# A change to a kernel

A Trainium2 kernel in Tile. Each change is traced through the code before it is run; then its result is given, and at the end why.

## The inputs

From the reference program:

~~~python
D_MODEL = 1024
BATCH = 1
SEQ = 256
DEPTH = 2
H_A = 8
D_A = 64
H_I = 4
D_I = 64
TOPK_MAX = 256
H_B = 4
D_B = 64
D_FF = 2816
CONV_W = 3
PLE_DIM = 256
ROPE_THETA = 10000.0
Q_BLOCK = 128
EPS = 1e-6
W_A = H_A * D_A
W_B = H_B * 2 * D_B
N_IN = W_A + D_A + D_A + H_I * D_I + D_I + H_I + 2 * (H_B * 2 * D_B) + W_B + 2 * D_MODEL
kernel_name = 'hybrid_dsa_diffattn_convffn_ple'
_drawn_inputs = setup_inputs
def setup_inputs(seed: int = 0) -> dict:
    key = jax.random.key(seed)
    ks = jax.random.split(key, 24)
    f32 = jnp.float32
    def nrm(k, shape, scale):
        return jax.random.normal(k, shape, f32) * scale
    def gain(k, shape):
        return 1.0 + 0.05 * jax.random.normal(k, shape, f32)
    return {
        'x': nrm(ks[0], (BATCH, SEQ, D_MODEL), 1.0),
        'p': nrm(ks[1], (DEPTH, BATCH, SEQ, PLE_DIM), 1.0),
        'g_mix_norm': gain(ks[2], (DEPTH, D_MODEL)),
        'w_in': nrm(ks[3], (DEPTH, D_MODEL, N_IN), D_MODEL ** -0.5),
        'g_qa': gain(ks[4], (DEPTH, D_A)),
        'g_ka': gain(ks[5], (DEPTH, D_A)),
        'g_qb': gain(ks[6], (DEPTH, D_B)),
        'g_kb': gain(ks[7], (DEPTH, D_B)),
        'lam_q1': nrm(ks[8], (DEPTH, D_B), 0.1),
        'lam_k1': nrm(ks[9], (DEPTH, D_B), 0.1),
        'lam_q2': nrm(ks[10], (DEPTH, D_B), 0.1),
        'lam_k2': nrm(ks[11], (DEPTH, D_B), 0.1),
        'g_subln': gain(ks[12], (DEPTH, 2 * D_B)),
        'w_branch_a': nrm(ks[13], (DEPTH, W_A, D_MODEL), W_A ** -0.5),
        'w_branch_b': nrm(ks[14], (DEPTH, W_B, D_MODEL), W_B ** -0.5),
        'w_out': nrm(ks[15], (DEPTH, D_MODEL, D_MODEL), D_MODEL ** -0.5),
        'g_ffn_norm': gain(ks[16], (DEPTH, D_MODEL)),
        'w_up': nrm(ks[17], (DEPTH, D_MODEL, 2 * D_FF), D_MODEL ** -0.5),
        'conv_w': nrm(ks[18], (DEPTH, CONV_W, 2 * D_FF), CONV_W ** -0.5),
        'conv_b': nrm(ks[19], (DEPTH, 2 * D_FF), 0.02),
        'w_down': nrm(ks[20], (DEPTH, D_FF, D_MODEL), D_FF ** -0.5),
        'g_ple_norm': gain(ks[21], (DEPTH, D_MODEL)),
        'w_ple_gate': nrm(ks[22], (DEPTH, D_MODEL, D_MODEL), D_MODEL ** -0.5),
        'w_ple_proj': nrm(ks[23], (DEPTH, PLE_DIM, D_MODEL), PLE_DIM ** -0.5),
    }
def setup_inputs(seed=0):
    import zlib
    import numpy as np
    out = dict(_drawn_inputs(seed))
    spreads = {}
    factors = {'g_qa': 6.04,
     'g_ka': 5.461,
     'lam_q1': 3.551,
     'lam_k2': 3.165,
     'conv_b': 2.766,
     'g_ple_norm': 4.495}
    for name, (base, spread) in spreads.items():
        noise = np.random.default_rng([zlib.crc32(name.encode()), seed]).standard_normal(out[name].shape)
        drawn = base * np.exp(spread * noise) if base else spread * noise
        out[name] = __import__('jax').numpy.asarray(drawn.astype(out[name].dtype))
    for name, factor in factors.items():
        out[name] = (out[name] * factor).astype(out[name].dtype)
    return out
~~~

## The kernel

This version passes the check below. Parts that the changes do not touch are left out, as marked.

~~~python
import math
from contextlib import ExitStack
import concourse.bass as bass
import concourse.tile as tile
from concourse import mybir
from concourse.masks import make_identity
from concourse._compat import with_exitstack
F32 = mybir.dt.float32
F32R = mybir.dt.float32r
BF16 = mybir.dt.bfloat16
AF = mybir.ActivationFunctionType
ALU = mybir.AluOpType
AX = mybir.AxisListType
PSUM = bass.MemoryType.PSUM
P = 128
L = 256
D = 1024
DEPTH = 2
DFF = 2816
NF = DFF // P
KD = D // P
TOPK = 64
EPS = 1e-6
NEG = -1.0e30
SENT = -3.0e38
SENT_T = -2.0e38
C_IDX, C_QB, C_KB, C_VB, C_QA, C_G, C_BR, C_OUT, C_PP, C_UP, C_DN, C_PG = (
    0, 4, 8, 12, 16, 20, 36, 44, 52, 54, 98, 120)
NCHUNK = 128
CW = 1024
RAWS, SPLITS, AHEAD = 5, 7, 5
NALL = DEPTH * NCHUNK
N_IDX = 452
NBLK = 18
N_WARM = (7, 2)
HALF = [slice(0, 512), slice(512, D)]
LIMIT_US = 3.5
LAG_US = 0.25
SIDE_US = 2
P_TOPK = 2
MA, MB = 0.9, 0.9
EXP_US = (1.75, 2.2)
BANK_US = 0.9
ORDER_A = [(0, 1), (1, 1), (0, 0), (1, 0)]
ORDER_B = [(0, 1), (0, 0), (1, 1), (1, 0)]
TAIL_K = 4
T_AT = 1
BEHIND_US = 2
MORE = (1, 2)
TAB_US = 1.8
MID_N = 3
MID_0 = 2
MID_M = 2
MID_P = 2
POOL_0 = 6
NONE = (0.0, 0.0, 0.0)
class Room:
    def __init__(self, n):
        self.n = n
class Side:
    def __init__(self):
        self.threads = []
        self.pe = self.dve = self.act = self.exp = 0.0
        self.free, self.taken = [0.0] * 4, 0
    def room(self, n):
        return all(self.free[(self.taken + j) % 4] <= self.pe for j in range(n))
    def spawn(self, gen, prio=1):
        self.threads.append([prio, gen, 0.0, 0])
        self.threads.sort(key=lambda t: t[0])
    def work(self, pe=0.0, dve=0.0, act=0.0):
        self.pe += pe
        if dve:
            self.dve = max(self.dve, self.pe) + dve
        if act:
            self.act = max(self.act, self.pe) + act
    def tick(self):
        start = self.pe
        for t in list(self.threads):
# ... lines 79 to 105 left out
            if dve or act:
                t[2] = end + LAG_US
    def until(self, done):
        while not done():
            assert self.threads
            self.tick()
            self.pe += 0.5
@with_exitstack
def decoder_kernel(ctx: ExitStack, tc: tile.TileContext, x, pT, ws, fc, tb, gf, rope, out):
    nc = tc.nc
    const = ctx.enter_context(tc.tile_pool(name="const", bufs=1))
    wpool = ctx.enter_context(tc.tile_pool(name="wpool", bufs=1))
    blk = ctx.enter_context(tc.tile_pool(name="blk", bufs=NBLK))
    sm = ctx.enter_context(tc.tile_pool(name="sm", bufs=2))
    T2 = dict(tag="t2", bufs=10)
    ps_acc = ctx.enter_context(tc.tile_pool(name="ps_acc", bufs=4, space=PSUM))
    ps_tp = ctx.enter_context(tc.tile_pool(name="ps_tp", bufs=4, space=PSUM))
    ctx.enter_context(tc.manual_schedule())
    side = Side()
    h = const.tile([P, 2, D], F32, name="h")
    xv = x.rearrange("(i p) d -> p i d", p=P)
    fcs = [const.tile([P, 193], F32, name=f"fc{l}") for l in range(DEPTH)]
    nc.scalar.dma_start(fcs[0][:, 0:16], fc[0][:, 0:16])
    warm = sm.tile([P, 1024], BF16, name="warm", **T2)
    nc.vector.memset(warm, 0.0)
    mhalf = const.tile([P, 8], F32, name="mhalf")
    nc.vector.memset(mhalf, -0.5)
    nc.scalar.activation(sm.tile([P, 8], F32, name="pw", bufs=4), mhalf, AF.Copy)
    ident = const.tile([P, P], F32, name="ident")
    make_identity(nc, ident)
    wps = ps_acc.tile([P, 512], F32, name="acc")
    def warm_up(n):
        for _ in range(n):
            nc.tensor.matmul(wps, warm[:, :P], warm[:, :512], start=True, stop=True)
# ... lines 140 to 142 left out
    def on_pool(c):
        return C_UP + POOL_0 <= c < C_DN
    def dma_next(step=CW):
        l, c = divmod(nx["dma"], NCHUNK)
        raw = wpool.tile([P, CW], F32, name="raw", bufs=RAWS)
        for a in range(0, CW, step):
            nc.sync.dma_start(raw[:, a:a + step], ws[l, c][:, a:a + step])
        raws[nx["dma"]] = raw
        nx["dma"] += 1
    def split_hi():
        raw = raws[nx["hi"]]
        wh = wpool.tile([P, CW], F32R, name="wh", bufs=SPLITS)
        wl = wpool.tile([P, CW], F32R, name="wl", bufs=SPLITS)
        parts[nx["hi"]] = (wh, wl)
        nc.scalar.activation(wh, raw, AF.Copy)
        side.work(act=0.95)
        nx["hi"] += 1
    def split_lo():
        raw = raws.pop(nx["lo"])
        wh, wl = parts[nx["lo"]]
# ... lines 163 to 173 left out
    def split_piece(a, n):
        if a == 0:
            parts[nx["hi"]] = (wpool.tile([P, CW], F32R, name="wh", bufs=SPLITS),
                               wpool.tile([P, CW], F32R, name="wl", bufs=SPLITS))
        raw, (wh, wl) = raws[nx["hi"]], parts[nx["hi"]]
        nc.scalar.activation(wh[:, a:a + n], raw[:, a:a + n], AF.Copy)
        nc.vector.tensor_sub(wl[:, a:a + n], raw[:, a:a + n], wh[:, a:a + n].bitcast(F32))
        if a + n == CW:
            raws.pop(nx["lo"])
            nx["hi"] += 1
            nx["lo"] += 1
            dma_next()
    def prepare(n_lo, n_hi):
        while nx["lo"] < min(n_lo, NALL):
            if nx["hi"] == nx["lo"]:
                split_hi()
            split_lo()
        while nx["hi"] < min(n_hi, NALL):
            split_hi()
    def chunk(l, c):
        nx["cur"] = nx["held"] = idx = l * NCHUNK + c
        prepare(idx + 1, idx + 1)
        return parts.pop(idx)
    def tick():
        side.tick()
        if nx["cur"] >= 2:
            n = min(nx["lo"] + 2, nx["cur"] + AHEAD, nx["held"] + SPLITS - 1)
            prepare(n, n + 1)
    def stream(l, c0, n=512):
        cur = {}
        def w(q):
            c, r = divmod(q, 2)
            if c not in cur:
                cur[c] = chunk(l, c0 + c)
            wh, wl = cur[c]
            return wh[:, r * 512:r * 512 + n], wl[:, r * 512:r * 512 + n]
        return w
# ... lines 211 to 214 left out
    tbs = [sm.tile([P, 512], F32, name=f"tbl{l}", **T2) for l in range(1)]
    rp = const.tile([P, 2, 2, 64], F32, name="rp")
    def load_tables():
        nc.sync.dma_start(rp, rope)
        nc.sync.dma_start(tbs[0], tb[0])
        nc.sync.dma_start(fcs[0][:, 16:], fc[0][:, 16:])
        nc.sync.dma_start(fcs[1], fc[1])
# ... lines 222 to 225 left out
    cm = const.tile([P, L], F32, name="cm")
# ... lines 227 to 229 left out
    identb = const.tile([P, P], BF16, name="identb")
    nc.gpsimd.tensor_copy(identb, ident)
    cmb = const.tile([P, P], BF16, name="cmb")
    nc.gpsimd.tensor_copy(cmb, cm[:, P:])
    def rpow(dst, src, mul, add):
        n = src.shape[-1]
        t = sm.tile([P, 8], F32, name="pw", bufs=4)
        nc.gpsimd.tensor_scalar(t[:, :n], src, mul, add, op0=ALU.mult, op1=ALU.add)
        nc.gpsimd.tensor_tensor(dst, t[:, :n], mhalf[:, :n], op=ALU.pow)
    def sq_half(ss, hf, tiles=(0, 1)):
        for i in tiles:
            junk = sm.tile([P, 512], F32, name="junk", **T2)
            nc.scalar.activation(junk, h[:, i, HALF[hf]], AF.Square, scale=1.0 / 32, accum_out=ss[hf][:, i:i + 1])
    def new_ss():
        return [sm.tile([P, 2], F32, name=f"ss{a}") for a in range(2)]
    def rstd(ss, c=slice(0, 2)):
        rs = sm.tile([P, 2], F32, name="rstd", bufs=2)[:, c]
        t = sm.tile([P, 2], F32, name="sst", bufs=2)[:, c]
        nc.gpsimd.tensor_scalar(t, ss[0][:, c], 1.0, EPS, op0=ALU.mult, op1=ALU.add)
        nc.gpsimd.tensor_tensor(t, t, ss[1][:, c], op=ALU.add)
        nc.gpsimd.tensor_tensor(rs, t, mhalf[:, c], op=ALU.pow)
        return rs
    def b4(name, dt=F32):
        return blk.tile([P, 4, L], dt, tag="blk", name=name)
    def tp(shape):
        side.free[side.taken % 4] = side.pe + BANK_US
        side.taken += 1
        return ps_tp.tile(shape, F32, name="tp")
    class HL:
        def __init__(self, name, n=KD):
            self.t = [b4(name, F32R).rearrange("p (k a) t -> p k a t", a=2) for _ in range(n // 2)]
        def hi(self, k):
            return self.t[k // 2][:, k % 2, 0, :]
        def lo(self, k):
            return self.t[k // 2][:, k % 2, 1, :]
        def pair(self, k):
            return self.t[k // 2][:, k % 2, :, :]
        def two(self, k, cols=slice(0, L)):
            return (self.t[k // 2][:, :, a, cols] for a in range(2))
    def split_T2(srcs, hf, k0, scale, x, between=None):
        hi, lo = x.two(4 * hf + k0)
        n = 1 if callable(scale) else 2
# ... lines 272 to 279 left out
        for a in range(0, 2, n):
# ... lines 281 to 284 left out
            if between:
                between(a)
    def split_T(srcs, hf, scale, x):
        for k0 in (0, 2):
            split_T2(srcs, hf, k0, scale, x)
    def split_T_side(srcs, hf, scale, x, flag):
        for k0 in (0, 2):
            yield Room(2 if callable(scale) else 1)
            split_T2(srcs, hf, k0, scale, x)
            yield 0.45, 0.8, 0.3
        flags.add(flag)
    flags = set()
    def gemm_a(x, ks, weights, n, evict, mid=None, before_evict=None, outer=0, quiet=False):
        acc = [ps_acc.tile([P, 512], F32, name="acc") for _ in range(2)]
        nk = len(ks)
        first = nk - outer
        steps = [(q, (0, 1)) for q in range(first)] + [(q, (i,)) for i in range(2) for q in range(first, nk)]
        done = 0
        for s, (q, tiles) in enumerate(steps):
            if mid and s in mid:
                mid[s]()
            wh, wl = weights(q)
            if q >= first:
                nx["held"] = nx["cur"] - (nk - 1) // 2 + q // 2 if tiles[0] else nx["cur"] - (q - first) // 2
            for i in tiles:
                a, b = x.hi(ks[q])[:, i * P:(i + 1) * P], x.lo(ks[q])[:, i * P:(i + 1) * P]
                o = acc[i][:, :n]
                nc.tensor.matmul(o, a, wh, start=q == 0, stop=False)
                nc.tensor.matmul(o, a, wl, start=False, stop=False)
                nc.tensor.matmul(o, b, wh, start=False, stop=q == nk - 1)
                side.pe += 0.65
                done += 1
            if q == nk - 1:
                if before_evict and 1 in tiles:
                    before_evict()
                for i in tiles:
                    evict(i, acc[i])
            if done % 4 == 0 and not quiet:
                tick()
    def tables(l, t):
# ... lines 325 to 327 left out
        for gi, nm in enumerate(("qa", "ka", "qb", "kb")):
            rt[nm] = sm.tile([P, 2, 2, 64], F32, name=f"rt_{nm}", bufs=1)
        gsub = sm.tile([P, 1], F32, name="gsub")
        nlam = sm.tile([P, 1], F32, name="nlam")
        env = dict(rt=rt, gsub=gsub, nlam=nlam)
        def work():
            for nm in ("ka", "qb", "kb", "qa"):
                gi = ("qa", "ka", "qb", "kb").index(nm)
                g = t[:, gi * 64:(gi + 1) * 64]
                nc.vector.tensor_mul(rt[nm][:, :, 0, :], rp[:, :, 0, :], g.unsqueeze(1).broadcast_to([P, 2, 64]))
                for a, b in ((0, 32), (32, 0)):
                    nc.vector.tensor_mul(rt[nm][:, :, 1, a:a + 32], rp[:, :, 1, a:a + 32],
                                         g[:, b:b + 32].unsqueeze(1).broadcast_to([P, 2, 32]))
            yield 0.0, TAB_US, 0.0
            nc.vector.tensor_scalar(gsub, f[:, 192:193], 1.0 - lam_init, None, op0=ALU.mult)
            lm = sm.tile([P, 4], F32, name="lm")
            lj = sm.tile([P, 2, 64], F32, name="lj", bufs=1)
            lv = t[:, 256:512].rearrange("p (a b) -> p a b", b=64)
            nc.vector.tensor_mul(lj, lv[:, 0:2, :], lv[:, 2:4, :])
            nc.vector.reduce_sum(lm[:, 0:2], lj, axis=AX.X)
            nc.scalar.activation(lm[:, 2:4], lm[:, 0:2], AF.Exp)
            yield 0.0, 0.5, 0.1
            nc.vector.tensor_sub(nlam, lm[:, 3:4], lm[:, 2:3])
            nc.vector.tensor_scalar(nlam, nlam, -lam_init, None, op0=ALU.add)
        return env, work()
    def rope_rows(dst, src, n, tabs, i, dup=False):
        m1 = sm.tile([P, 8, 64], F32, name="m1", **T2)[:, :n, :]
        m2 = sm.tile([P, 8, 64], F32, name="m2", **T2)[:, :n, :]
        tA = tabs[:, i, 0, :].unsqueeze(1)
        nc.vector.tensor_mul(m1, src, tA.broadcast_to([P, n, 64]))
        for a, b in ((0, 32), (32, 0)):
            tB = tabs[:, i, 1, a:a + 32].unsqueeze(1)
            nc.vector.tensor_mul(m2[:, :, a:a + 32], src[:, :, b:b + 32], tB.broadcast_to([P, n, 32]))
        if dup:
            nc.vector.tensor_add(dst, m1.broadcast_to([P, 2, 64]), m2.broadcast_to([P, 2, 64]))
        else:
            nc.vector.tensor_add(dst, m1, m2)
    def head_ss(src, n):
        sq = sm.tile([P, 8, 64], F32, name="sq", **T2)[:, :n, :]
        ss = sm.tile([P, 8], F32, name="hss", bufs=3)
        nc.scalar.activation(sq, src, AF.Square)
        nc.vector.reduce_sum(ss[:, :n], sq, axis=AX.X)
        return ss[:, :n]
    def transposed(srcs, nb, dst):
        for b0 in range(0, nb, 2):
            n = min(2, nb - b0)
            pt = tp([P, 2, L])
            for j in range(n):
                for i in range(2):
                    nc.tensor.transpose(pt[:, j, i * P:(i + 1) * P],
                                        srcs[i][:, (b0 + j) * P:(b0 + j + 1) * P], ident)
            nc.scalar.activation(dst[:, b0:b0 + n, :], pt[:, :n, :], AF.Copy)
# ... lines 380 to 382 left out
    def begin(k0):
        split_T2([h[:, i, HALF[0]] for i in range(2)], 0, k0, lambda k: g0[:, k:k + 1], u,
                 lambda j: split_piece(j * 512, 512))
# ... lines 386 to 389 left out
    for l in range(DEPTH):
# ... lines 391 to 396 left out
        def mid():
            for k0 in (0, 2):
                split_T2([h[:, i, HALF[1]] for i in range(2)], 1, k0, lambda k: g_mix[:, k:k + 1], u)
                if l == 0:
                    prepare(3 + k0 // 2, 3 + k0 // 2)
            if l:
                norm()
        def more():
            prepare(nx["lo"] + MORE[0], nx["lo"] + MORE[1])
        def norm():
            if l == 0:
                side.dve += BEHIND_US
                side.spawn(th, 0)
                sq_half(ss, 0)
            sq_half(ss, 1)
            st["rs"] = rstd(ss)
            st["rsh"] = sm.tile([P, 2], F32, name="rsh")
            nc.gpsimd.tensor_scalar(st["rsh"], st["rs"], 0.5, None, op0=ALU.mult)
        def project(c0, n, name, mid=None):
            pr = [sm.tile([P, 512], F32, name=f"pr{name}", **T2) for _ in range(2)]
            def ev(i, acc):
                nc.scalar.activation(pr[i][:, :n], acc[:, :n], AF.Copy, scale=st["rs"][:, i:i + 1])
            gemm_a(u, range(KD), stream(l, c0, n), n, ev, mid)
            return pr
        kT = sm.tile([P, L], F32, name="kT", bufs=1)
        kiT = sm.tile([P, L], F32, name="kiT", bufs=1)
        va = sm.tile([P, 2, 64], F32, name="va", bufs=1)
        qT, rqs, mask = {}, {}, [None, None]
        def index_side(pi):
            kk, iq, wvs = [], [], []
            for i in range(2):
                v = pi[i]
                nc.scalar.activation(va[:, i, :], v[:, 64:128], AF.Copy)
                kki = sm.tile([P, 4, 64], F32, name="kk")
                rope_rows(kki[:, 0:2, :], v[:, 0:64].unsqueeze(1), 1, rt["ka"], i, dup=True)
                rope_rows(kki[:, 2:4, :], v[:, 384:448].unsqueeze(1), 1, rt["i"], i, dup=True)
                rk = sm.tile([P, 1], F32, name="rk")
                rpow(rk, head_ss(v[:, 0:64].unsqueeze(1), 1), 1.0 / 64, EPS)
                iqi = sm.tile([P, 4, 64], F32, name="iq")
                rope_rows(iqi, v[:, 128:384].rearrange("p (a b) -> p a b", b=64), 4, rt["i"], i)
                nc.scalar.activation(kki[:, 0:2, :], kki[:, 0:2, :], AF.Copy, scale=rk)
                wv = sm.tile([P, 4], F32, name="wv")
                nc.vector.tensor_scalar(wv, v[:, 448:452], 0.0625, None, op0=ALU.mult)
                kk.append(kki.rearrange("p a b -> p (a b)"))
                iq.append(iqi.rearrange("p a b -> p (a b)"))
                wvs.append(wv)
                yield 0.0, 2.8, 0.0
            yield Room(2)
            pt = tp([P, 2, L])
            for j in range(2):
                for i in range(2):
                    nc.tensor.transpose(pt[:, j, i * P:(i + 1) * P], kk[i][:, j * P:(j + 1) * P], ident)
            nc.scalar.activation(kT, pt[:, 0, :], AF.Copy)
            nc.scalar.activation(kiT, pt[:, 1, :], AF.Copy)
            iqT = sm.tile([P, 2, L], F32, name="iqT", **T2)
            transposed(iq, 2, iqT)
            yield 0.9, 0.0, 1.2
            rels = []
            for i in range(2):
                S = P * (i + 1)
                yield Room(2)
                rel = b4("rel")[:, :, :S]
                ps = [tp([P, 2, L]) for _ in range(2)]
                for b in range(2):
                    for r in range(2):
                        nc.tensor.matmul(ps[r][:, b, :S], iqT[r * 64:(r + 1) * 64, b, i * P:(i + 1) * P],
                                         kiT[r * 64:(r + 1) * 64, :S], start=True, stop=True)
                for r in range(2):
                    nc.scalar.activation(rel[:, r:4:2, :], ps[r][:, :, :S], AF.Relu)
                rels.append(rel)
                yield 0.85 * (i + 1), 0.0, 0.9
            side.spawn(select_side(rels, wvs), P_TOPK)
        def select_side(rels, wvs):
            scs = []
            for i in range(2):
                S = P * (i + 1)
                sc = sm.tile([P, L], F32, name="sc")[:, :S]
# ... lines 474 to 480 left out
            m8 = [sm.tile([P, 8], F32, name=f"m8{i}", bufs=1) for i in range(2)]
# ... lines 482 to 488 left out
            for i in range(2):
                S = P * (i + 1)
                mk = sm.tile([P, L], BF16, name=f"mk{i}", bufs=1)[:, :S]
# ... lines 492 to 499 left out
        def heads_side(pr, nm, is_q):
            rows, rq = [], []
            for i in range(2):
                v = pr[i].rearrange("p (a b) -> p a b", b=64)
                q = sm.tile([P, 512], F32, name="qr", **T2)
                q3 = q.rearrange("p (a b) -> p a b", b=64)
                r_ = sm.tile([P, 8], F32, name="rq", bufs=6)
                if is_q:
                    rope_rows(q3, v, 8, rt[nm], i)
                    rpow(r_, head_ss(v, 8), 1.0, 64 * EPS)
                else:
                    rpow(r_, head_ss(v, 8), 1.0 / 64, EPS)
                    rope_rows(q3, v, 8, rt[nm], i)
                    nc.vector.tensor_mul(q3, q3, r_.unsqueeze(2).broadcast_to([P, 8, 64]))
                rows.append(q)
                rq.append(r_.rearrange("p (b r) -> p r b", r=2))
                yield 0.0, (3.4 if nm == "kb" else 2.2), 0.0
            rqs[nm] = rq
            yield Room(2)
            qT[nm] = b4("qT")
            transposed(rows, 4, qT[nm])
            yield 0.9, 0.0, 1.0
            flags.add(nm)
        def maps(qn, product, i, hq, mk):
            S = P * (i + 1)
            n = mk.shape[1]
            mx, nb, sums = (sm.tile([P, 2, 2], F32, name=nm, bufs=4) for nm in ("mx", "nb", "sums"))
            rq = rqs[qn][i][:, :, 2 * hq:2 * hq + 2]
            pe = b4("pe")[:, :, :S]
            pss = [tp([P, 2, L]) for _ in range(2)]
            mk2 = mk.unsqueeze(1).broadcast_to([P, 2, n])
            for r in range(2):
                nc.tensor.matmul(pss[r][:, :, S - n:S], identb, mk2, start=True, stop=False, skip_group_check=True)
            for m in range(2):
                for r in range(2):
                    product(pss[r][:, m, :S], 2 * hq + m, r, slice(i * P, (i + 1) * P), S)
            for r in range(2):
                nc.vector.reduce_max(mx[:, r, :], pss[r][:, :, :S], axis=AX.X)
            nc.vector.scalar_tensor_tensor(nb, mx, -1.0, rq, op0=ALU.mult, op1=ALU.mult)
            for r in range(2):
                for m in range(2):
                    nc.scalar.activation(pe[:, 2 * m + r, :], pss[r][:, m, :S], AF.Exp,
                                         bias=nb[:, r, m:m + 1], scale=rq[:, r, m:m + 1],
                                         accum_out=sums[:, r, m:m + 1])
            return pe, sums
        def ptrans(src, nh, i):
            nb = i + 1
            n = nh * nb
            dst = blk.tile([P, 8, P], F32, tag="blk", name="pt")
            for a in range(0, n, 4):
                w = min(4, n - a)
                pt = tp([P, 4, P])
                for j in range(w):
                    hh, sb = divmod(a + j, nb)
                    nc.tensor.transpose(pt[:, j, :], src[:, hh, sb * P:(sb + 1) * P], ident)
                nc.scalar.activation(dst[:, a:a + w, :], pt[:, :w, :], AF.Copy)
            return dst
        ob = blk.tile([P, 2, 512], F32, tag="blk", name="ob")
        def product_b(o_, b, r, ts, S):
            rs_ = slice(r * 64, (r + 1) * 64)
            nc.tensor.matmul(o_, qT["qb"][rs_, b, ts], qT["kb"][rs_, b, :S], start=False, stop=True,
                             skip_group_check=True)
        def product_a(o_, b, r, ts, S):
            rs_ = slice(r * 64, (r + 1) * 64)
            nc.tensor.matmul(o_, qT["qa"][rs_, b, ts], kT[rs_, :S], start=False, stop=True, skip_group_check=True)
        def mixer_b(hq, i):
            while not {"qb", "kb"} <= flags:
                yield NONE
            yield Room(2)
            pe, sums = maps("qb", product_b, i, hq, cmb)
            yield 0.9 + 0.9 * i, 0.8 + 0.6 * i, MA + MB * i, EXP_US[i]
            rcp = sm.tile([P, 2, 2], F32, name="rcp", bufs=4)
            cf = sm.tile([P, 2], F32, name="cf", bufs=4)
            nc.vector.reciprocal(rcp, sums)
            nc.vector.scalar_tensor_tensor(cf, rcp[:, 1, :], nlam, sums[:, 0, :], op0=ALU.mult, op1=ALU.mult)
            for m in range(2):
                nc.vector.scalar_tensor_tensor(pe[:, 2 * m, :], pe[:, 2 * m + 1, :], cf[:, m:m + 1],
                                               pe[:, 2 * m, :], op0=ALU.mult, op1=ALU.add)
            yield 0.0, 0.7 + 0.3 * i, 0.0
            while "vb" not in flags:
                yield NONE
            yield Room(1)
            pt = ptrans(pe[:, 0:4:2, :], 2, i)
            yield 0.25 + 0.25 * i, 0.0, 0.3 + 0.2 * i
            yield Room(1)
            po = tp([P, 4, P])[:, 0:2, :]
            for m in range(2):
                b = 2 * hq + m
                for sb in range(i + 1):
                    nc.tensor.matmul(po[:, m, :], pt[:, m * (i + 1) + sb, :],
                                     vb[sb][:, b * P:(b + 1) * P], start=sb == 0, stop=sb == i)
            sq = sm.tile([P, 2, P], F32, name="osq", **T2)
            ss_ = sm.tile([P, 2], F32, name="oss")
            for m in range(2):
                nc.scalar.activation(sq[:, m, :], po[:, m, :], AF.Square, accum_out=ss_[:, m:m + 1])
            r1 = rcp[:, 0, :]
            for _ in range(2):
                nc.vector.tensor_mul(ss_, ss_, r1)
            ff = sm.tile([P, 2], F32, name="ff")
            rpow(ff, ss_, 1.0 / P, EPS)
            yield 0.4 * (i + 1), 0.5, 1.6
            nc.vector.tensor_mul(ff, ff, r1)
            nc.vector.tensor_mul(ob[:, i, hq * 256:(hq + 1) * 256].rearrange("p (b c) -> p b c", c=P), po,
                                 ff.unsqueeze(2).broadcast_to([P, 2, P]))
            yield 0.0, 0.4, 0.0
            flags.add(("b", hq, i))
        o = {}
        def o_parts():
            if not o:
                o["x"] = HL("o")
            return o["x"]
        def mixer_a(hq, i):
            while not {"qa", "mask"} <= flags:
                yield NONE
            yield Room(2)
            pe, sums = maps("qa", product_a, i, hq, mask[i])
            yield 0.9 + 0.9 * i, 0.8 + 0.6 * i, MA + MB * i, EXP_US[i]
            rcp = sm.tile([P, 2, 2], F32, name="rcp", bufs=4)
            nc.vector.reciprocal(rcp, sums)
            for hh in range(4):
                nc.vector.tensor_scalar(pe[:, hh, :], pe[:, hh, :], rcp[:, hh % 2, hh // 2:hh // 2 + 1], None,
                                        op0=ALU.mult)
            yield 0.0, 0.9 + 0.3 * i, 0.0
            yield Room(i + 1)
            pt = ptrans(pe, 4, i)
            yield 0.5 + 0.5 * i, 0.0, 0.5 + 0.5 * i
            yield Room(1)
            nb = i + 1
            ptv = pt[:, :4 * nb, :].rearrange("p (m r s) t -> p m r s t", r=2, s=nb)
            po = tp([P, 2, L])[:, 0, :].rearrange("p (m t) -> p m t", t=P)
            for sb in range(nb):
                for r in range(2):
                    nc.tensor.matmul(po[r * 64:(r + 1) * 64], va[:, sb, :], ptv[:, :, r, sb, :],
                                     start=sb == 0, stop=sb == i)
            x = o_parts()
            hi, lo = x.two(2 * hq, slice(i * P, (i + 1) * P))
            nc.scalar.activation(hi, po, AF.Copy)
            nc.vector.tensor_sub(lo, po, hi.bitcast(F32))
            yield 0.85 * nb, 0.4, 0.35
            flags.add(("a", hq, i))
        def o_side():
            while not {("b", hq, i) for hq, i in ORDER_B} <= flags:
                yield NONE
            for k0 in (0, 2):
                yield Room(1)
                split_T2([ob[:, 0, :], ob[:, 1, :]], 1, k0, gsub, o_parts())
                yield 0.45, 0.8, 0.3
            flags.add("ob")
        pi = project(C_IDX, N_IDX, "i", {MID_N: mid} if l else {MID_0: mid, 6: norm, 7: more})
        side.spawn(index_side(pi), 0)
        side.spawn(heads_side(project(C_QB, 512, "q"), "qb", True), 0)
        side.spawn(heads_side(project(C_KB, 512, "q"), "kb", False), 0)
        for hq, i in ORDER_B:
            side.spawn(mixer_b(hq, i), 1)
        vb = project(C_VB, 512, "v")
        flags.add("vb")
        side.spawn(o_side(), 1)
        side.spawn(heads_side(project(C_QA, 512, "q"), "qa", True), 0)
        for hq, i in ORDER_A:
            side.spawn(mixer_a(hq, i), 1)
        tg = {}
        for g in (1, 0):
            for hf in range(2):
                tg[g, hf] = blk.tile([P, 2, 512], F32, tag="blk", name="tg")
                def ev(i, acc):
                    nc.scalar.activation(tg[g, hf][:, i, :], acc, AF.Tanh, scale=st["rsh"][:, i:i + 1])
                gemm_a(u, range(KD), stream(l, C_G + 8 * (1 - g) + 4 * hf), 512, ev)
        side.until(lambda: "ob" in flags)
        for hf in range(2):
            def ev_b(i, acc):
                t_ = tg[1, hf][:, i, :]
                nc.vector.scalar_tensor_tensor(t_, t_, 1.0, acc, op0=ALU.add, op1=ALU.mult)
                side.work(dve=0.6)
            gemm_a(o["x"], range(4, 8), stream(l, C_BR + 2 * hf), 512, ev_b)
        side.until(lambda: {("a", hq, i) for hq, i in ORDER_A} <= flags)
        px = sm.tile([P, 2, L], F32, name="px", **T2)
        nc.scalar.dma_start(px, pT[l])
        m = HL("m")
        msrc = [[tg[0, hf][:, i, :] for i in range(2)] for hf in range(2)]
        for hf in range(2):
            def ev_a(i, acc):
                t_ = tg[0, hf][:, i, :]
                nc.vector.scalar_tensor_tensor(t_, t_, 1.0, acc, op0=ALU.add, op1=ALU.mult)
                nc.vector.tensor_add(t_, t_, tg[1, hf][:, i, :])
                side.work(dve=1.2)
            if hf:
                side.spawn(split_T_side(msrc[0], 0, 0.5, m, "m0"))
            gemm_a(o["x"], range(4), stream(l, C_BR + 4 + 2 * hf), 512, ev_a)
        side.until(lambda: "m0" in flags)
        ss = new_ss()
        pxs = HL("px", 2)
        u = HL("u")
        gb = blk.tile([P, D], F32, tag="blk", name="gb")
        nc.scalar.dma_start(gb, gf[l])
        un = []
        def ev_n(i, acc):
            nc.vector.tensor_add(h[:, i, HALF[1]], h[:, i, HALF[1]], acc)
            sq_half(ss, 1, (i,))
            rs = rstd(ss, slice(i, i + 1))
            un.append(blk.tile([P, 2, 512], F32, tag="blk", name="un"))
            for hf in range(2):
                nc.vector.scalar_tensor_tensor(un[i][:, hf, :], h[:, i, HALF[hf]], rs, gb[:, HALF[hf]],
                                               op0=ALU.mult, op1=ALU.mult)
        def ffn_T(i, hf):
            for k in (0, 2):
                pt = tp([P, 4, P])[:, 0:2, :]
                for j in range(2):
                    nc.tensor.transpose(pt[:, j, :], un[i][:, hf, (k + j) * P:(k + j + 1) * P], ident)
                hi, lo = u.two(4 * hf + k, slice(i * P, (i + 1) * P))
                nc.scalar.activation(hi, pt, AF.Copy)
                nc.vector.tensor_sub(lo, pt, hi.bitcast(F32))
        for hf in range(2):
            def ev(i, acc):
                nc.vector.tensor_add(h[:, i, HALF[hf]], h[:, i, HALF[hf]], acc)
            def mid_m():
                split_T(msrc[1], 1, 0.5, m)
            if hf:
                pxh, pxl = pxs.two(0)
                nc.scalar.activation(pxh, px, AF.Copy)
                nc.vector.tensor_sub(pxl, px, pxh.bitcast(F32))
                gemm_a(m, range(KD), stream(l, C_OUT + 4), 512, ev_n, {13: lambda: ffn_T(0, 0)}, outer=KD)
            else:
                gemm_a(m, range(KD), stream(l, C_OUT), 512, ev, {MID_M: mid_m})
                sq_half(ss, 0)
        pp = [blk.tile([P, 2, 512], F32, tag="blk", name="pp") for _ in range(2)]
        pw = stream(l, C_PP)
        ffn_T(0, 1)
        full = []
        for hf in range(2):
            gemm_a(pxs, range(2), lambda q: pw(2 * hf + q), 512, lambda i, acc: full.append((hf, i, acc)),
                   before_evict=lambda: ffn_T(1, hf), quiet=True)
        for hf, i, acc in full:
            nc.scalar.activation(pp[hf][:, i, :], acc, AF.Copy, scale=0.5)
        gx = []
        made = {}
        def part_products(c, acc, ks):
            wh, wl = (t.rearrange("p (k f) -> p k f", f=P) for t in made[c])
            for k in ks:
                nc.tensor.matmul(acc, wh[:, k, :], u.pair(k), start=k == 0, stop=False)
            for k in ks:
                nc.tensor.matmul(acc[:, 0, :], wl[:, k, :], u.hi(k), start=False, stop=k == KD - 1)
        def products(c):
            if c - C_UP >= 2:
                made[c] = chunk(l, c)
                acc = tp([P, 2, L])
                part_products(c, acc, range(KD))
                return acc
            if c == C_UP:
                cs = (c, c + 1)
                for c_ in cs:
                    made[c_] = chunk(l, c_)
                accs = [tp([P, 2, L]) for _ in cs]
                for ks in (range(KD // 2), range(KD // 2, KD)):
                    for c_, acc in zip(cs, accs):
                        part_products(c_, acc, ks)
                made["accs"] = accs
            return made["accs"][c - C_UP]
        def start(acc, w, c, act_too):
            pu = acc[:, 0, :]
            cl = sm.tile([P, L], F32, name="cl", bufs=3)
            nc.scalar.activation(cl, acc[:, 1, :], AF.Copy)
            act_too()
            nc.vector.tensor_add(pu, pu, cl)
            nc.scalar.activation(c, pu, AF.Identity, bias=w[:, 3:4], scale=w[:, 2:3])
            def taps():
                for sh in (1, 2):
                    nc.vector.scalar_tensor_tensor(c[:, sh:], pu[:, :L - sh], w[:, 2 - sh:3 - sh], c[:, sh:],
                                                   op0=ALU.mult, op1=ALU.add)
            return taps
        def gated(cc, g):
            hi, lo = g.two(0)
            yield lambda: nc.scalar.activation(cc[0], cc[0], AF.Gelu_apprx_tanh)
            yield lambda: nc.vector.tensor_mul(cc[1], cc[1], cc[0])
            yield lambda: nc.scalar.activation(hi, cc[1], AF.Copy)
            yield lambda: nc.vector.tensor_sub(lo, cc[1], hi.bitcast(F32))
        def nothing():
            pass
        last = l == DEPTH - 1
        steps, taps = [nothing] * 4, nothing
        for fb in range(NF):
            if fb == NF - 4 and not last:
                tbl = sm.tile([P, 512], F32, name="tbl", **T2)
                nc.scalar.dma_start(tbl, tb[l + 1])
            if fb % 2 == 0:
                cc = [sm.tile([P, 2, L], F32, name="cv", **T2) for _ in range(2)]
# ... lines 785 to 807 left out
        def wdn(c):
            if c not in dn:
                dn[c] = chunk(l, C_DN + c)
            return dn[c]
        def down_side(u):
            split_gen = split_T_side([h[:, i, HALF[0]] for i in range(2)], 0, lambda k: g_ple[:, k:k + 1], u, "d0")
            yield from split_gen
            sq_half(ss, 0)
            yield 0.0, 0.0, 1.1
        for hf in range(2):
            acc = [ps_acc.tile([P, 512], F32, name="acc") for _ in range(2)]
# ... lines 819 to 837 left out
        def mid_p():
            split_T([h[:, i, HALF[1]] for i in range(2)], 1, lambda k: g_ple[:, k:k + 1], u)
            sq_half(ss, 1)
            rs = rstd(ss)
            rg["rs"] = sm.tile([P, 2], F32, name="rsg")
            nc.gpsimd.tensor_scalar(rg["rs"], rs, 0.5, None, op0=ALU.mult)
        def gate(i, cols, hf, acc):
            hv = h[:, i, cols]
            n = acc.shape[1]
            off = cols.start - 512 * hf
            sg = sm.tile([P, 512], F32, name="sg", **T2)[:, :n]
            nc.scalar.activation(sg, acc, AF.Tanh, scale=rg["rs"][:, i:i + 1])
            nc.vector.scalar_tensor_tensor(sg, sg, 1.0, pp[hf][:, i, off:off + n], op0=ALU.add, op1=ALU.mult)
            nc.vector.tensor_add(hv, hv, sg)
            if last:
                nc.sync.dma_start(out[i * P:(i + 1) * P, cols], hv)
        gemm_a(u, range(KD), stream(l, C_PG), 512, lambda i, acc: gate(i, HALF[0], 0, acc), {MID_P: mid_p})
        if not last:
            nxt, nss = HL("u"), new_ss()
            g_nxt = fcs[l + 1][:, 0:8]
            def nxt_side():
                yield from split_T_side([h[:, i, HALF[0]] for i in range(2)], 0, lambda k: g_nxt[:, k:k + 1],
                                        nxt, "n0")
                sq_half(nss, 0)
                yield 0.0, 0.0, 1.1
            side.spawn(nxt_side())
            gemm_a(u, range(KD), stream(l, C_PG + 4), 512, lambda i, acc: gate(i, HALF[1], 1, acc))
            u, ss = nxt, nss
        else:
            pieces = [(i, c, ps_acc.tile([P, 512], F32, name="acc")[:, :256]) for i in range(2) for c in range(2)]
            def part(piece, ks, cs):
                i, c, acc = piece
                for k in ks:
                    a, b = u.hi(k)[:, i * P:(i + 1) * P], u.lo(k)[:, i * P:(i + 1) * P]
                    w0 = k % 2 * 512 + c * 256
                    wh, wl = (w[:, w0:w0 + 256] for w in cs[k // 2])
                    nc.tensor.matmul(acc, a, wh, start=k == 0, stop=False)
                    nc.tensor.matmul(acc, a, wl, start=False, stop=False)
                    nc.tensor.matmul(acc, b, wh, start=False, stop=k == KD - 1)
            cs = []
            for k0 in range(0, KD - TAIL_K, 2):
                cs.append(chunk(l, C_PG + 4 + k0 // 2))
                for piece in pieces:
                    part(piece, (k0, k0 + 1), cs)
                side.pe += 2.6
                tick()
            cs += [chunk(l, C_PG + 4 + k0 // 2) for k0 in range(KD - TAIL_K, KD, 2)]
            for piece in pieces:
                part(piece, range(KD - TAIL_K, KD), cs)
                i, c, acc = piece
                gate(i, slice(512 + c * 256, 768 + c * 256), 1, acc)
def _layout(np, inp):
    def kc(w):
        return w.reshape(w.shape[0] // P, P, w.shape[1])
    def a_chunks(w):
        k, n = w.shape
        w = kc(w).reshape(k // P, P, n // 512, 512).transpose(2, 0, 1, 3)
        w = w.reshape(-1, P, 512)
        return w.reshape(-1, 2, P, 512).transpose(0, 2, 1, 3).reshape(-1, P, CW)
    ws = []
    for l in range(DEPTH):
        w_in = inp["w_in"][l]
        parts = []
        wi = np.concatenate([w_in[:, 512:964], np.zeros((D, 512 - N_IDX), np.float32)], axis=1)
        parts.append(a_chunks(wi))
        for c0, c1 in ((964, 1476), (1476, 1988), (1988, 2500), (0, 512), (3524, 4548), (2500, 3524)):
            parts.append(a_chunks(w_in[:, c0:c1]))
        a, b = a_chunks(inp["w_branch_a"][l]), a_chunks(inp["w_branch_b"][l])
        parts += [b, a]
        parts.append(a_chunks(inp["w_out"][l]))
        parts.append(a_chunks(inp["w_ple_proj"][l]))
        up = inp["w_up"][l].reshape(KD, P, 2, NF, P).transpose(3, 2, 1, 0, 4)
        parts.append(up.reshape(2 * NF, P, CW))
        parts.append(a_chunks(inp["w_down"][l]))
        parts.append(a_chunks(inp["w_ple_gate"][l]))
        ws.append(np.concatenate(parts, axis=0))
    ws = np.stack(ws)
    fc = []
    tb = []
    gf = []
    for l in range(DEPTH):
        cw = np.concatenate([inp["conv_w"][l], inp["conv_b"][l][None]], axis=0)
        cw = cw.reshape(4, 2 * NF, P).transpose(2, 1, 0).reshape(P, -1)
        gs = [inp[k][l].reshape(KD, P).T for k in ("g_mix_norm", "g_ple_norm")]
        fc.append(np.concatenate(gs + [cw, inp["g_subln"][l].reshape(P, 1)], axis=1))
        row = np.concatenate([inp[k][l] for k in ("g_qa", "g_ka", "g_qb", "g_kb",
                                                  "lam_q1", "lam_q2", "lam_k1", "lam_k2")])
        tb.append(np.broadcast_to(row[None], (P, 512)))
        gf.append(np.broadcast_to(inp["g_ffn_norm"][l][None], (P, D)))
    pT = inp["p"][:, 0].transpose(0, 2, 1).reshape(DEPTH, 2, P, L).transpose(0, 2, 1, 3)
    inv = (1.0 / (np.float32(10000.0) ** (np.arange(0, 64, 2, dtype=np.float32) / np.float32(64)))).astype(np.float32)
    ang = np.arange(L, dtype=np.float32)[:, None] * inv[None, :]
    c, s = np.cos(ang).astype(np.float32), np.sin(ang).astype(np.float32)
    rope = np.stack([np.concatenate([c, c], 1), np.concatenate([-s, s], 1)], axis=1)
    rope = rope.reshape(2, P, 2, 64).transpose(1, 0, 2, 3)
    return {"x": inp["x"][0], "pT": pT, "ws": ws, "fc": np.stack(fc), "tb": np.stack(tb), "gf": np.stack(gf), "rope": rope}
def kernel(**inputs):
# ... lines 935 to 940 left out
    for name, a in _layout(np, inp).items():
        a = np.ascontiguousarray(a)
        arrays[name] = a
        args.append(nc.dram_tensor(name, a.shape, mybir.dt.from_np(a.dtype), kind="ExternalInput").ap())
    out = nc.dram_tensor("out", (L, D), F32, kind="ExternalOutput").ap()
# ... lines 946 to 950 left out
~~~

## The check

Each version is built for the chip and then run in the instruction-level simulator with its race detector on. The run must end, and the outputs must be finite and agree with the reference within bounds. A version can fail by a data race, a semaphore race, a deadlock, NaN or inf, wrong values, a read of memory that it has not written, or a refusal by the build. The simulator fills memory that was never written with NaN and refuses most reads of bytes that still belong to an earlier tile. Tile gives a tile its slot at its first write; tiles of one tag take their slots in the order in which the code first writes them, while other ready work may be reordered; a deadlock over slots is found when the kernel is built.

## Change 1, to the kernel above

~~~diff
--- before.py
+++ after.py
@@ -41,8 +41,6 @@
 MA, MB = 0.9, 0.9
 EXP_US = (1.75, 2.2)
 BANK_US = 0.9
-ORDER_A = [(0, 1), (1, 1), (0, 0), (1, 0)]
-ORDER_B = [(0, 1), (0, 0), (1, 1), (1, 0)]
 TAIL_K = 4
 T_AT = 1
 BEHIND_US = 2
@@ -520,28 +518,42 @@
             transposed(rows, 4, qT[nm])
             yield 0.9, 0.0, 1.0
             flags.add(nm)
-        def maps(qn, product, i, hq, mk):
+        def scores(qn, product, i, hq, mk):
             S = P * (i + 1)
             n = mk.shape[1]
-            mx, nb, sums = (sm.tile([P, 2, 2], F32, name=nm, bufs=4) for nm in ("mx", "nb", "sums"))
+            mx, nb, sums = (sm.tile([P, 2, 2], F32, name=nm, bufs=8) for nm in ("mx", "nb", "sums"))
             rq = rqs[qn][i][:, :, 2 * hq:2 * hq + 2]
             pe = b4("pe")[:, :, :S]
             pss = [tp([P, 2, L]) for _ in range(2)]
             mk2 = mk.unsqueeze(1).broadcast_to([P, 2, n])
             for r in range(2):
                 nc.tensor.matmul(pss[r][:, :, S - n:S], identb, mk2, start=True, stop=False, skip_group_check=True)
-            for m in range(2):
+            def products():
+                for m in range(2):
+                    for r in range(2):
+                        product(pss[r][:, m, :S], 2 * hq + m, r, slice(i * P, (i + 1) * P), S)
+            def exps():
                 for r in range(2):
-                    product(pss[r][:, m, :S], 2 * hq + m, r, slice(i * P, (i + 1) * P), S)
-            for r in range(2):
-                nc.vector.reduce_max(mx[:, r, :], pss[r][:, :, :S], axis=AX.X)
-            nc.vector.scalar_tensor_tensor(nb, mx, -1.0, rq, op0=ALU.mult, op1=ALU.mult)
-            for r in range(2):
-                for m in range(2):
-                    nc.scalar.activation(pe[:, 2 * m + r, :], pss[r][:, m, :S], AF.Exp,
-                                         bias=nb[:, r, m:m + 1], scale=rq[:, r, m:m + 1],
-                                         accum_out=sums[:, r, m:m + 1])
-            return pe, sums
+                    nc.vector.reduce_max(mx[:, r, :], pss[r][:, :, :S], axis=AX.X)
+                nc.vector.scalar_tensor_tensor(nb, mx, -1.0, rq, op0=ALU.mult, op1=ALU.mult)
+                for r in range(2):
+                    for m in range(2):
+                        nc.scalar.activation(pe[:, 2 * m + r, :], pss[r][:, m, :S], AF.Exp,
+                                             bias=nb[:, r, m:m + 1], scale=rq[:, r, m:m + 1],
+                                             accum_out=sums[:, r, m:m + 1])
+                return pe, sums
+            return products, exps
+        def maps(ready, qn, product, hq, mk, rest, prio):
+            while not ready():
+                yield NONE
+            yield Room(4)
+            todo = [scores(qn, product, i, hq, mk(i)) for i in (1, 0)]
+            for products, _ in todo:
+                products()
+            got = [exps() for _, exps in todo]
+            yield 2.0, 2.2, 2 * MA + MB, sum(EXP_US)
+            for i, g in zip((1, 0), got):
+                side.spawn(rest(hq, i, *g), prio)
         def ptrans(src, nh, i):
             nb = i + 1
             n = nh * nb
@@ -562,12 +574,7 @@
         def product_a(o_, b, r, ts, S):
             rs_ = slice(r * 64, (r + 1) * 64)
             nc.tensor.matmul(o_, qT["qa"][rs_, b, ts], kT[rs_, :S], start=False, stop=True, skip_group_check=True)
-        def mixer_b(hq, i):
-            while not {"qb", "kb"} <= flags:
-                yield NONE
-            yield Room(2)
-            pe, sums = maps("qb", product_b, i, hq, cmb)
-            yield 0.9 + 0.9 * i, 0.8 + 0.6 * i, MA + MB * i, EXP_US[i]
+        def mixer_b(hq, i, pe, sums):
             rcp = sm.tile([P, 2, 2], F32, name="rcp", bufs=4)
             cf = sm.tile([P, 2], F32, name="cf", bufs=4)
             nc.vector.reciprocal(rcp, sums)
@@ -608,12 +615,7 @@
             if not o:
                 o["x"] = HL("o")
             return o["x"]
-        def mixer_a(hq, i):
-            while not {"qa", "mask"} <= flags:
-                yield NONE
-            yield Room(2)
-            pe, sums = maps("qa", product_a, i, hq, mask[i])
-            yield 0.9 + 0.9 * i, 0.8 + 0.6 * i, MA + MB * i, EXP_US[i]
+        def mixer_a(hq, i, pe, sums):
             rcp = sm.tile([P, 2, 2], F32, name="rcp", bufs=4)
             nc.vector.reciprocal(rcp, sums)
             for hh in range(4):
@@ -638,7 +640,7 @@
             yield 0.85 * nb, 0.4, 0.35
             flags.add(("a", hq, i))
         def o_side():
-            while not {("b", hq, i) for hq, i in ORDER_B} <= flags:
+            while not {("b", hq, i) for hq in range(2) for i in range(2)} <= flags:
                 yield NONE
             for k0 in (0, 2):
                 yield Room(1)
@@ -649,14 +651,14 @@
         side.spawn(index_side(pi), 0)
         side.spawn(heads_side(project(C_QB, 512, "q"), "qb", True), 0)
         side.spawn(heads_side(project(C_KB, 512, "q"), "kb", False), 0)
-        for hq, i in ORDER_B:
-            side.spawn(mixer_b(hq, i), 1)
+        for hq in range(2):
+            side.spawn(maps(lambda: {"qb", "kb"} <= flags, "qb", product_b, hq, lambda i: cmb, mixer_b, 1), 1)
         vb = project(C_VB, 512, "v")
         flags.add("vb")
         side.spawn(o_side(), 1)
         side.spawn(heads_side(project(C_QA, 512, "q"), "qa", True), 0)
-        for hq, i in ORDER_A:
-            side.spawn(mixer_a(hq, i), 1)
+        for hq in range(2):
+            side.spawn(maps(lambda: {"qa", "mask"} <= flags, "qa", product_a, hq, lambda i: mask[i], mixer_a, 1), 1)
         tg = {}
         for g in (1, 0):
             for hf in range(2):
@@ -671,7 +673,7 @@
                 nc.vector.scalar_tensor_tensor(t_, t_, 1.0, acc, op0=ALU.add, op1=ALU.mult)
                 side.work(dve=0.6)
             gemm_a(o["x"], range(4, 8), stream(l, C_BR + 2 * hf), 512, ev_b)
-        side.until(lambda: {("a", hq, i) for hq, i in ORDER_A} <= flags)
+        side.until(lambda: {("a", hq, i) for hq in range(2) for i in range(2)} <= flags)
         px = sm.tile([P, 2, L], F32, name="px", **T2)
         nc.scalar.dma_start(px, pT[l])
         m = HL("m")
@@ -717,7 +719,7 @@
                 pxh, pxl = pxs.two(0)
                 nc.scalar.activation(pxh, px, AF.Copy)
                 nc.vector.tensor_sub(pxl, px, pxh.bitcast(F32))
-                gemm_a(m, range(KD), stream(l, C_OUT + 4), 512, ev_n, {13: lambda: ffn_T(0, 0)}, outer=KD)
+                gemm_a(m, range(KD), stream(l, C_OUT + 4), 512, ev_n, {14: lambda: ffn_T(0, 0)}, outer=KD)
             else:
                 gemm_a(m, range(KD), stream(l, C_OUT), 512, ev, {MID_M: mid_m})
                 sq_half(ss, 0)
@@ -727,7 +729,7 @@
         full = []
         for hf in range(2):
             gemm_a(pxs, range(2), lambda q: pw(2 * hf + q), 512, lambda i, acc: full.append((hf, i, acc)),
-                   before_evict=lambda: ffn_T(1, hf), quiet=True)
+                   {1: lambda: ffn_T(1, 0)} if hf else None, lambda: hf and ffn_T(1, 1), quiet=True)
         for hf, i, acc in full:
             nc.scalar.activation(pp[hf][:, i, :], acc, AF.Copy, scale=0.5)
         gx = []
@@ -864,13 +866,14 @@
             gemm_a(u, range(KD), stream(l, C_PG + 4), 512, lambda i, acc: gate(i, HALF[1], 1, acc))
             u, ss = nxt, nss
         else:
-            pieces = [(i, c, ps_acc.tile([P, 512], F32, name="acc")[:, :256]) for i in range(2) for c in range(2)]
+            pieces = [(i, c, n, ps_acc.tile([P, 512], F32, name="acc")[:, :n])
+                      for i, c, n in ((0, 0, 512), (1, 0, 256), (1, 256, 256))]
             def part(piece, ks, cs):
-                i, c, acc = piece
+                i, c, n, acc = piece
                 for k in ks:
                     a, b = u.hi(k)[:, i * P:(i + 1) * P], u.lo(k)[:, i * P:(i + 1) * P]
-                    w0 = k % 2 * 512 + c * 256
-                    wh, wl = (w[:, w0:w0 + 256] for w in cs[k // 2])
+                    w0 = k % 2 * 512 + c
+                    wh, wl = (w[:, w0:w0 + n] for w in cs[k // 2])
                     nc.tensor.matmul(acc, a, wh, start=k == 0, stop=False)
                     nc.tensor.matmul(acc, a, wl, start=False, stop=False)
                     nc.tensor.matmul(acc, b, wh, start=False, stop=k == KD - 1)
@@ -884,8 +887,8 @@
             cs += [chunk(l, C_PG + 4 + k0 // 2) for k0 in range(KD - TAIL_K, KD, 2)]
             for piece in pieces:
                 part(piece, range(KD - TAIL_K, KD), cs)
-                i, c, acc = piece
-                gate(i, slice(512 + c * 256, 768 + c * 256), 1, acc)
+                i, c, n, acc = piece
+                gate(i, slice(512 + c, 512 + c + n), 1, acc)
 def _layout(np, inp):
     def kc(w):
         return w.reshape(w.shape[0] // P, P, w.shape[1])
~~~

### Trace

1. Hunks in order.
   - `ORDER_A`/`ORDER_B` are removed.
   - `maps` becomes `scores` plus a generator `maps`, which builds i=1 and i=0 together. It takes four `tp` banks under `Room(4)` and two `pe` tiles (tag "blk"); `mx`/`nb`/`sums` go from 4 to 8 bufs.
   - `mixer_b`/`mixer_a` lose their wait and score part and receive `pe, sums`.
   - `o_side` and one `until` spell out the four flags; the spawns become two `maps` per mixer.
   - `ffn_T(0, 0)` moves from step 13 to 14.
   - `ffn_T(1, 0)` and `ffn_T(1, 1)` both move into the second PLE projection.
   - The last tail has three pieces, of 512, 256 and 256 columns, instead of four of 256.

2. Removed names. Both constants were used in `o_side`, in the spawns and in `until`; all are rewritten. The flags `("b", hq, i)` and `("a", hq, i)` are still added at the mixers' ends, for hq and i in 0..1. No printed use of the constants remains.

3. Who writes before the first read in `scores`? `ready()` demands {"qb","kb"}, or {"qa","mask"}. `heads_side` sets `rqs[nm]` and `qT[nm]` before `flags.add(nm)`, and the generator calls `scores` only after the `while`. `mk(i)` is called there too, so `mask[i]` is read late, after "mask". The lines that set "mask" are partly left out, but the same flag guards as before. `kT` and `va` come from `index_side`, which spawns `select_side` only at its end.

4. PSUM groups. A `tp([P, 2, L])` is 2·256·4 = 2048 bytes, one bank. PE order is: mask into bank A (i=1, r=0), B (i=1, r=1), C, D (i=0), then the eight products.
   Could one `start=True` clear another group's bits? The Trainium skill's PSUM page confines the clear to the 2 KiB bank and the written quadrants; A to D are four banks, and each has one start, before its products. For mixer b, i=1, the mask covers columns 128..255 of each m; the products overwrite 0..127, where bits are clear, and add on 128..255. For i=0, S-n=0 and all 128 columns are added to. The sums match the old ones.

5. Can `maps` block itself? Four banks are live in a pool of four. Products depend only on masks and `qT`; `exps()` for i=1 then i=0 reads them afterwards. PE needs nothing later, so the four banks drain. `mx`, `nb`, `sums` and `pe` are created for i=1 then i=0 and first written in that order.

6. Can another thread hold a bank across a yield while `maps` takes four? `mixer_b` does: `po = tp(...)` is read by the `tensor_mul` after `yield 0.4 * (i + 1), 0.5, 1.6`. `side.free` is only a time guess of `BANK_US = 0.9`.
   If `maps` for hq=1 were issued in that gap, its fourth mask matmul would wait for `po`. The release would lie on VectorE behind a `reduce_max` whose products follow that matmul on PE: a cycle.
   Is the gap reachable? `maps` hq=1 is spawned at the same moment as hq=0, and sits ahead of every `mixer_b`, which `spawn` appends and sorts stably by prio 1. Loud gemms tick every 4 products of about 0.65, so 2.6 passes per tick, and hq=1 normally finds `Room(4)` within a few ticks. A `mixer_b` needs the `rcp` step, `ptrans` and then `po`, each behind a yield. hq=1 thus comes first unless the scheduler holds it for several ticks after the mixers are spawned. That code in `tick` is left out, so the possibility is low but not closed outright.

7. The same question for `maps` of mixer a against a late `mixer_b` `po`: it also needs "mask", set after `select_side` at priority 2, the lowest, while mixer b runs at 1. `mixer_a` evicts its own `po` within the step that writes it, so two `maps` of a cannot meet one.

8. Slots of "blk", 18 of them.
   - During b: `u` 4, `ob` 1, `rel` 2, qb/kb 2, `pe` 4 make 13; qa makes 14.
   - During a with b finished: `u` 4, `o` 4, `tg` 4, `ob` 1, `qa` 1, `pe` 4 make at most 18 at the second `maps`. It fits.
   - After it `qa` is dead, so one transient `pt` beside four `pe` again gives at most 18, and `ptrans` then frees its `pe`.
   - More would need all b mixers alive alongside `o` and every `tg`, which the priorities of step 7 make unlikely.

9. Small tiles. `sums` lives in up to four b mixers, and eight bufs cover four more. `rcp` stays at 4 with four mixers per branch. The growth is a few hundred bytes.

10. Spawning inside a tick: the loop runs over `list(self.threads)`, and `index_side` already spawns at its end. The children enter `threads` before the parent ends, so `assert self.threads` in `until` holds. `side.until` advances `pe` by 0.5, so `Room(4)` comes true.

11. `ffn_T(0, 0)` at step 14: with `outer=KD`, tile 0 takes steps 0..7 and `ev_n(0)` runs at 7, so `un[0]` is written. The PLE calls have two steps. For hf=0, `mid` is None and `hf and ...` gives 0. For hf=1, `ffn_T(1, 0)` runs at s=1 and `ffn_T(1, 1)` before eviction at q=1. Each k half of `u` for tile 1 is written once, before `products(C_UP)`. The argument order `evict, mid, before_evict` fits `gemm_a`. `ffn_T` reads its banks in place, so its `tp` use drains.

12. Tail pieces: (0,0,512), (1,0,256), (1,256,256). `w0 + n` is at most 512+512 = 1024. The first accumulator is 512 fp32, exactly a bank; three of four `ps_acc` are used. `gate` gets `slice(512, 1024)`, `slice(512, 768)` and `slice(768, 1024)`; `off` is 0, 0, 256, and the widths equal `acc.shape[1]`. All output columns are written once, and k=0 starts while k=7 stops.

13. Weighing: values, coverage and flags are consistent. The riskiest new access is the fourth mask matmul in `maps` while a `po` may be held; what keeps it apart is that `maps` for hq=1 stands ahead of the mixers in the stable sort and normally gets its `Room(4)` within a few ticks. A deadlock there or in the 18 slots is the residual risk; the forecast is a pass.

Verdict before the run: it passes the check (chance of passing: 75 in 100).

### Result

The version passed the check. It also gave the right result on a Trainium2 chip.

## Why change 1 passed

A near version failed with a data race:

~~~text
PsumBankConflict: PSUM bank conflict (core 0): PE WRITE(tp_814) and the earlier PE WRITE(tp_814) both use PSUM bank 6, partitions 0-31, and nothing orders them: the earlier instruction is PE instruction #296 and engine PE is only synchronized with PE instructions through #250. PSUM collision: two Tensor Engine matmuls from different row tiles (stationary operands at SBUF partitions 0 and 64, tiling mode 64x128) write the same PSUM bank quadrant (partitions 0-127 and 0-127) without ordering. The PE array runs different row tiles of one tiling mode concurrently; on trn2 this is NRT error 1004 (PSUM_COLLISION) at 4 or more fp32 columns per matmul and silently wrong sums at 1-2 columns.
[cut]
~~~

From that version to this one (the hunks that bear on the fault; 2 others are left out):

~~~diff
--- before.py
+++ after.py
@@ -522,17 +522,15 @@
             S = P * (i + 1)
             n = mk.shape[1]
-            mx, nb, sums = (sm.tile([P, 2, 2], F32, name=nm, bufs=4) for nm in ("mx", "nb", "sums"))
+            mx, nb, sums = (sm.tile([P, 2, 2], F32, name=nm, bufs=8) for nm in ("mx", "nb", "sums"))
             rq = rqs[qn][i][:, :, 2 * hq:2 * hq + 2]
             pe = b4("pe")[:, :, :S]
             pss = [tp([P, 2, L]) for _ in range(2)]
             mk2 = mk.unsqueeze(1).broadcast_to([P, 2, n])
-            for a in range(2):
-                for r in range(2):
-                    rows = slice(64 * (r ^ a), 64 * (r ^ a) + 64)
-                    nc.tensor.matmul(pss[r][:, :, S - n:S], identb[rows, :], mk2[rows], start=a == 0, stop=False,
-                                     skip_group_check=True)
-            for m in range(2):
-                for r in range(2):
-                    product(pss[r][:, m, :S], 2 * hq + m, r, slice(i * P, (i + 1) * P), S)
+            for r in range(2):
+                nc.tensor.matmul(pss[r][:, :, S - n:S], identb, mk2, start=True, stop=False, skip_group_check=True)
+            def products():
+                for m in range(2):
+                    for r in range(2):
+                        product(pss[r][:, m, :S], 2 * hq + m, r, slice(i * P, (i + 1) * P), S)
             def exps():
                 for r in range(2):
~~~

The place that could most easily break is PSUM writes by row tiles in `scores`. Products read stationary rows `slice(r * 64, (r + 1) * 64)`, so r=0 and r=1 are different row tiles. They write `pss[r]`, a separate bank per r, so each bank meets one 64-row tile only. The mask write `nc.tensor.matmul(pss[r][:, :, S - n:S], identb, mk2, start=True` uses all 128 rows and therefore is not one of two row tiles of 64x128.

The near version instead looped `for a in range(2)` with `rows = slice(64 * (r ^ a), 64 * (r ^ a) + 64)` and `identb[rows, :]`. Bank r then received rows 64·r at a=0 and the other half at a=1. The message names this: partitions 0 and 64, mode 64x128, same bank quadrant, nothing ordering them. The exact pair is likely the two mask halves; a second half against the following product also mixes row tiles.

The rule comes from the message and the Trainium skill's PSUM page: different row tiles may not access one PSUM bank at the same time, and software must prevent it. Writing each mask in one matmul over all 128 rows leaves only the products as 64-row tiles, and those keep row tile r with bank r. This version passed in the simulator and gave the right result on the chip.

The trace in hindsight. The forecast was right, but the trace never tested row tiles. Step 4 treats only the clearing of bits and separate starts; it lists the four banks yet not which 64 rows write each, so the fault of the near version would have escaped it.

Steps 1 and 5 have false words. Step 1 says that `ffn_T(1, 0)` and `ffn_T(1, 1)` both move into the second PLE projection; the old `before_evict=lambda: ffn_T(1, hf)` already ran `ffn_T(1, 1)` there, so only `ffn_T(1, 0)` moves. Step 5: "Products depend only on masks and `qT`"; `product_a` also reads `kT[rs_, :S]`, which step 3 covers.

The recounts of 2.6, 13, 14, 18, 1024 and s=14 hold. Steps 6 and 8 rested on left-out `tick` lines and on "unlikely". The pass settles that the built schedule deadlocked neither over four `tp` banks nor 18 "blk" slots; other schedules are not run.

To carry over. When a change splits or regroups matmuls over 64-row halves of the stationary operand, list for each PSUM bank which row tiles write it. Two different row tiles of one tiling mode must not write one bank quadrant without an ordering.
